# A change to a kernel

A Trainium2 kernel in Tile. Each change is traced through the code before it is run; then its result is given, and at the end why.

## The inputs

From the reference program:

~~~python
D_MODEL = 1024
BATCH = 1
SEQ = 512
DEPTH = 1
SSD_EXPAND = 2
SSD_D_INNER = SSD_EXPAND * D_MODEL
SSD_HEAD_DIM = 64
SSD_N_HEADS = SSD_D_INNER // SSD_HEAD_DIM
SSD_N_GROUPS = 4
SSD_D_STATE = 128
SSD_CONV = 4
SSD_CHUNK = 128
SSD_CONV_DIM = SSD_D_INNER + 2 * SSD_N_GROUPS * SSD_D_STATE
ATT_HEAD_DIM = 64
ATT_N_HEADS = D_MODEL // ATT_HEAD_DIM
ATT_N_KV = 4
ATT_WINDOW = 128
ATT_BLOCK = 128
ATT_SCALE = ATT_HEAD_DIM ** -0.5
ROPE_THETA = 500000.0
ROPE_DIM = ATT_HEAD_DIM // 4
MOE_N_GROUPS = 8
MOE_EXPERTS_PER_GROUP = 8
MOE_N_EXPERTS = MOE_N_GROUPS * MOE_EXPERTS_PER_GROUP
MOE_TOP_K = 2
MOE_D_FF = 256
MOE_BLOCK = 128
RMS_EPS = 1e-6
COL_Z = SSD_D_INNER
COL_XBC = SSD_CONV_DIM
COL_DT = SSD_N_HEADS
COL_Q = ATT_N_HEADS * ATT_HEAD_DIM
COL_K = ATT_N_KV * ATT_HEAD_DIM
COL_V = ATT_N_KV * ATT_HEAD_DIM
COL_GATE = D_MODEL
IN_COLS = COL_Z + COL_XBC + COL_DT + COL_Q + COL_K + COL_V + 2 * COL_GATE
DEPTH_2 = 2
N_META = 16
BLOCK_Q = 128
SB_HEADS = 16
EPS = 1e-6
def setup_inputs(seed=0):
    out = dict(first_inputs(seed))
    for name, value in second_inputs(seed + 1).items():
        if name != "x":
            out[name + "_2"] = value
    return out
def setup_inputs(seed=0):
    import zlib
    import numpy as np
    out = dict(_drawn_inputs(seed))
    spreads = {}
    factors = {'ssd_norm_g': 2.845,
     'q_norm_g': 8.0,
     'k_norm_g': 7.701,
     'sinks': 64.0,
     'b_router_group': 4.063,
     'b_router_expert': 4.328,
     'kv_norm_g_2': 2.823,
     'kv_k_norm_g_2': 6.59,
     'b_norm_g_2': 5.737,
     'b_q_norm_g_2': 5.703,
     'b_subln_g_2': 3.027}
    for name, (base, spread) in spreads.items():
        noise = np.random.default_rng([zlib.crc32(name.encode()), seed]).standard_normal(out[name].shape)
        drawn = base * np.exp(spread * noise) if base else spread * noise
        out[name] = __import__('jax').numpy.asarray(drawn.astype(out[name].dtype))
    for name, factor in factors.items():
        out[name] = (out[name] * factor).astype(out[name].dtype)
    return out
~~~

## The kernel

This version passes the check below. Parts that the changes do not touch are left out, as marked.

~~~python
import math
from contextlib import ExitStack, contextmanager
import numpy as np
import concourse.bass as bass
import concourse.tile as tile
from concourse import mybir
F32 = mybir.dt.float32
F32R = mybir.dt.float32r
BF16 = mybir.dt.bfloat16
I32 = mybir.dt.int32
AF = mybir.ActivationFunctionType
ALU = mybir.AluOpType
# ... lines 13 to 55 left out
class K:
# ... lines 57 to 61 left out
    def setup(self):
# ... lines 63 to 76 left out
        self.xs = ExitStack()
        self.xp = self.xs.enter_context(tc.tile_pool(name="xp", bufs=1, side="right"))
# ... lines 79 to 84 left out
    def S(self, dt=F32, name="s"):
        return self.act.tile([128, self.slot], dt, tag="s", bufs=self.NS, name=name)
# ... lines 87 to 113 left out
    def load_split(self, src, w, K=8, g=None):
        *_, W = self.split_steps(self.load(src, w), w, K, g)
        return W
    def split_steps(self, raw, w, K=8, g=None):
        h = self.st.tile([128, 2112], F32R, tag="wh", bufs=self.NSPL, name="wh")
        l = self.st.tile([128, 2112], F32R, tag="wl", bufs=self.NSPL, name="wl")
        n = 2 if g is None else K
        for i in range(n):
            x = slice(w // n * i, w // n * (i + 1))
            if g is None and self.pool_lo and i == 1:
                self.nc.scalar.activation(h[:, x], raw[:, x], AF.Copy)
                self.nc.gpsimd.tensor_tensor(l[:, x], raw[:, x], h[:, x].bitcast(F32), op=ALU.subtract)
# ... lines 126 to 133 left out
    def start_unit(self):
        self.unit = None
        if self.units:
# ... lines 137 to 139 left out
            h = self.st.tile([128, 2112], F32R, tag="wh", bufs=self.NSPL, name="wh")
            l = self.st.tile([128, 2112], F32R, tag="wl", bufs=self.NSPL, name="wl")
            def pieces():
                for i in range(0, w, w // 4):
                    x = slice(i, i + w // 4)
                    pin(self.nc.scalar.activation(h[:, x], raw[:, x], AF.Copy))
                    pin(self.nc.vector.tensor_tensor(l[:, x], raw[:, x], h[:, x].bitcast(F32), op=ALU.subtract))
# ... lines 147 to 151 left out
    def take(self):
        W, p = self.unit
# ... lines 154 to 156 left out
        return W
# ... lines 158 to 163 left out
    def split_to(self, h, l, src, scale=None):
        nc = self.nc
        if scale is None:
            nc.scalar.activation(h, src, AF.Copy)
            nc.vector.tensor_tensor(l, src, h.bitcast(F32), op=ALU.subtract)
        else:
            nc.scalar.activation(h, src, AF.Copy, scale=scale)
            nc.vector.scalar_tensor_tensor(l, src, scale, h.bitcast(F32), op0=ALU.mult, op1=ALU.subtract)
# ... lines 172 to 174 left out
    def mm3s(self, out, ah, al, bh, bl, K, step, start=True, stop=True):
        n = 3 * K
        i = 0
        for k in range(K):
            for a, b in ((ah, bh), (ah, bl), (al, bh)):
                self.mm(out, lhsT=a(k), rhs=b(k), start=start and i == 0, stop=stop and i == n - 1)
# ... lines 181 to 183 left out
    def mm(self, *a, **kw):
        self.nc.tensor.matmul(*a, **kw)
# ... lines 186 to 200 left out
    def evac(self, out, in_, scale=None):
        self.evac_n += 1
        if not self.evac_n % 2:
            self.nc.scalar.activation(out, in_, AF.Copy, scale=1.0 if scale is None else scale)
# ... lines 205 to 244 left out
    def block1_body(self):
# ... lines 246 to 301 left out
        for u in range(6):
            w = 264 if u < 4 else 256
            src = I["w_dq264"][u] if u < 4 else I["w_dq256"][u - 4]
            wh, wl = self.load_split(src, 8 * w)
            for t in range(4):
                p = self.PD()
                ts = slice(t * 128, (t + 1) * 128)
                self.mm3(p[:, :w], lambda k: hh[k][:, ts], lambda k: hl[k][:, ts], lambda k: wh[:, k], lambda k: wl[:, k])
# ... lines 310 to 358 left out
        for n in range(4):
            wh, wl = self.load_split(I["w_out"][n], 2048)
# ... lines 361 to 363 left out
            for t in range(4):
                ts = slice(t * 128, (t + 1) * 128)
                p = self.PD()
                self.mm3(p[:, :256], lambda k: mh[k][:, ts], lambda k: ml[k][:, ts], lambda k: wh[:, k], lambda k: wl[:, k])
# ... lines 368 to 402 left out
    def norm2(self, t, x2, N):
        nc = self.nc
        s, r = N["s"][:, t], N["r"][:, t]
        rows = slice(t * 128, (t + 1) * 128)
# ... lines 407 to 417 left out
    def h2_split(self, N, t0, t1):
        nc = self.nc
        for t in range(t0, t1):
            for h in N["h2"][t]:
# ... lines 422 to 424 left out
                x = nc.scalar.activation(hi, h, AF.Copy)
                if t == 3:
                    self.pin(x)
                nc.gpsimd.tensor_tensor(lo, h, hi.bitcast(F32), op=ALU.subtract)
    def logits(self, t, x2, N):
        nc = self.nc
        hT = []
        for i in range(2):
# ... lines 433 to 436 left out
            (nc.scalar.activation(hT[i], p, AF.Copy) if i else nc.vector.tensor_copy(hT[i], p))
# ... lines 438 to 456 left out
    def router(self):
# ... lines 458 to 494 left out
        self.PV.tensor_tensor(e, gl, bc(gm, 8), op=ALU.subtract)
        self.PV.tensor_tensor(e2, v2, v1, op=ALU.subtract)
# ... lines 497 to 555 left out
    def moe(self):
# ... lines 557 to 559 left out
        with pool(name="mt", bufs=1) as self.mt, pool(name="mr", bufs=1) as self.mr, pool(name="mp", bufs=1) as self.mp:
# ... lines 561 to 591 left out
            for e in range(64):
# ... lines 593 to 617 left out
                if e == 1:
                    self.full = nc.values_load(self.mxi[0:1, 0:1], min_val=0, max_val=512,
                                               skip_runtime_bounds_check_because="a token goes to an expert once at most")
# ... lines 621 to 628 left out
                if e == 59:
                    self.h2 = None
                    self.xs.close()
# ... lines 632 to 642 left out
                    x2 = [self.cb.tile([128, 2048], F32, name="x2a"), self.st_tile("wl")]
# ... lines 644 to 646 left out
                if e == 60:
# ... lines 648 to 650 left out
                    for k in range(8):
                        nc.scalar.activation(hT[k][:, 0:16], pm[:, k * 16:(k + 1) * 16], AF.Copy)
                    self.last_rows()
                if e == 61:
                    ys = []
                    for t in range(4):
                        ys.append(self.st_tile(("raw", "raw", "wh", "raw")[t]))
# ... lines 658 to 662 left out
                    for t in range(4):
                        for i in range(2):
                            c = slice(512 * i, 512 * i + 512)
# ... lines 666 to 677 left out
    def a_units(self):
        W = self.I["a_w_o"]
        return [(self.I["a_w_qkv"][i + hg], 2048, 8) for hg in range(4) for i in (0, 4, 8)] + [(W[u][:, :1280], 1280, 5) for u in range(4)] \
            + [(W[u][:, 1280:], 768, 3) for u in range(4)]
# ... lines 682 to 697 left out
    def expert_pair(self, hz, j):
# ... lines 699 to 701 left out
        for m in range(2):
# ... lines 703 to 707 left out
            c = slice(512 * m, 512 * m + 512)
            self.split_to(self.ysp[j][:, 0, c], self.ysp[j][:, 1, c], p, self.last_w[:, j:j + 1])
    def combine(self, hT, x2):
        nc = self.nc
        ps = {}
        def turn(k):
            ps[k] = self.P()
            for t in range(4):
                self.pin(nc.tensor.matmul(ps[k][:, 128 * t:128 * t + 128], lhsT=x2[t][:, k * 128:(k + 1) * 128], rhs=self.ident, start=t == 0, stop=False, skip_group_check=True))
        turn(0)
        turn(1)
        for k in range(8):
            p = ps.pop(k)
            for j in range(2):
                for x in range(2):
                    self.pin(nc.tensor.matmul(p, lhsT=self.ysp[j][:, x, k * 128:(k + 1) * 128], rhs=self.last_p[:, j], start=False, stop=j == 1 and x == 1, skip_group_check=True))
# ... lines 724 to 726 left out
    def group(self, g):
# ... lines 728 to 739 left out
        if not g:
            for k0 in (0, 4):
                pp = [self.P() for _ in range(2)]
                for t in range(4):
                    for k in range(k0, k0 + 4):
                        for j, x in enumerate(self.h2):
                            self.pin(nc.tensor.matmul(pp[k // 2 % 2][:, k % 2 * 256:k % 2 * 256 + 256], lhsT=x[2 * t + k // 4][:, k % 4 * 128:k % 4 * 128 + 128], rhs=perm[:, t],
                                                      start=t == 0 and j == 0 and k % 2 == 0, stop=t == 3 and j == 1, skip_group_check=True))
# ... lines 748 to 760 left out
    def overflow(self):
# ... lines 762 to 764 left out
        pa, tab, ph, pq, py, po = [self.P() for _ in range(6)]
# ... lines 766 to 769 left out
        S = 64 + CAP
        with tc.If(self.full > CAP):
            with tc.tile_pool(name="ov", bufs=1, side="right") as ov:
# ... lines 773 to 779 left out
                V.tensor_tensor(B, cum, nb, op=ALU.subtract)
# ... lines 781 to 820 left out
                n = nc.values_load(nbi[0:1, 0:1], min_val=0, max_val=NB, skip_runtime_bounds_check_because="1024 rows fill 1024 / CAP further blocks at most")
# ... lines 822 to 873 left out
    ring = [("raw", 3)] * 3 + [("wh", 2), ("wl", 2)] * 2 + [("mr", NMP)] * NMP
# ... lines 875 to 913 left out
    def expert_d(self, hT, e):
        nc, CAP = self.nc, self.CAP
        wd = self.moe_raw(e, 2)
        py = self.P()
# ... lines 918 to 922 left out
        nc.scalar.activation(y[0:CAP], py[0:CAP], AF.Copy)
        nc.vector.tensor_copy(y[64:64 + CAP], py[64:64 + CAP])
        self.scatter(y, self.idx[:, e:e + 1], 1)
    def sincos(self, posi):
# ... lines 927 to 938 left out
        for q, name in ((0.25, "cos"), (0.0, "sin")):
# ... lines 940 to 943 left out
            nc.vector.tensor_scalar(n, n, magic, None, op0=ALU.subtract)
# ... lines 945 to 953 left out
    def dt_prep(self, dq, dtb, alg):
# ... lines 955 to 961 left out
        nc.vector.scalar_tensor_tensor(nx, dt, 0.0, mx, op0=ALU.min, op1=ALU.subtract)
# ... lines 963 to 977 left out
        nc.vector.tensor_tensor(fl(dte), p2[:, :128], fl(ac), op=ALU.subtract)
# ... lines 979 to 986 left out
        at = self.S(name="acT")
        nc.vector.tensor_copy(at[0:32, :512], p3[0:32, :])
        self.acT = self.dr.tile([32, 512], F32, name="acT_d")
        nc.sync.dma_start(self.acT, at[0:32, :512])
# ... lines 991 to 1020 left out
        S = []
# ... lines 1022 to 1040 left out
    def swa_qk(self, dq, kd, kv, qc, kc, out):
# ... lines 1042 to 1053 left out
        for j in (2 * kv, 2 * kv + 1):
            p = turn(lambda t: dq[t][j // 4][:, j % 4 * 128:(j % 4 + 1) * 128])
            for par in range(2):
                s = self.S(F32R, name="qs")[:, :512]
                a, o = slice(64 * par, 64 * par + 64), slice(64 - 64 * par, 128 - 64 * par)
                nc.scalar.activation(s[a], p[a], AF.Copy, scale=qc[a])
                V.scalar_tensor_tensor(s[o], p[a], qc[a], s[a].bitcast(F32), op0=ALU.mult, op1=ALU.subtract)
# ... lines 1061 to 1063 left out
    def swa_scores(self, S, kv, n, mask, snk):
# ... lines 1065 to 1068 left out
        qs = slice(n * 128, (n + 1) * 128)
# ... lines 1070 to 1094 left out
        nc.vector.tensor_tensor(es.rearrange("p (a i) -> p a i", a=2), sk, mx2, op=ALU.subtract)
# ... lines 1096 to 1119 left out
    def swa_values(self, dq, kv, n, w):
        nc = self.nc
        qs = slice(n * 128, (n + 1) * 128)
# ... lines 1123 to 1136 left out
    def dense_x(self, conv, u0, u1, W=()):
# ... lines 1138 to 1156 left out
        for u in range(u0, u1):
            wh, wl = self.load_split(self.I["w_xbc"][u], 2048) if not W else W.pop(0)
            for i in range(2):
                ct = 2 * u + i
                ends.append((ct, self.conv_tile(wh, wl, i, conv[:, ct])))
# ... lines 1162 to 1167 left out
    def dense_z(self, u0, u1):
        nc = self.nc
        z_d = self.z_d
        for u in range(u0, u1):
            wh, wl = self.load_split(self.I["w_z"][u], 2048)
            for i in range(2):
                p = self.PD()
                cs = slice(i * 128, (i + 1) * 128)
                self.mm3(p, lambda k: wh[:, k, cs], lambda k: wl[:, k, cs], lambda k: self.hh[k][:, :512], lambda k: self.hl[k][:, :512])
# ... lines 1177 to 1181 left out
    def dense_g(self):
        nc = self.nc
        gate_d = self.gate_d
        for which in range(2):
            for n in range(4):
                wh, wl = self.load_split(self.I["w_gate_in"][4 * which + n], 2048)
                for t in range(4):
                    ts = slice(t * 128, (t + 1) * 128)
                    p = self.PD()
                    self.mm3(p[:, :256], lambda k: self.hh[k][:, ts], lambda k: self.hl[k][:, ts], lambda k: wh[:, k], lambda k: wl[:, k])
# ... lines 1192 to 1196 left out
    def attn_out(self, ya):
# ... lines 1198 to 1210 left out
        for n in range(4):
            wh, wl = self.load_split(self.I["w_attn_out"][n], 2048)
            for t in range(4):
# ... lines 1214 to 1217 left out
                ts = slice(t * 128, (t + 1) * 128)
                p = self.PD()
                self.mm3(p[:, :256], lambda k: oh[k][:, ts], lambda k: ol[k][:, ts], lambda k: wh[:, k], lambda k: wl[:, k])
                cs = slice((n % 2) * 256, (n % 2 + 1) * 256)
                nc.vector.scalar_tensor_tensor(ya[t][n // 2][:, cs], th[t][:, cs], 1.0, p[:, :256], op0=ALU.add, op1=ALU.mult)
                yield 1
    def ssd_out(self, g, st, acc):
        nc = self.nc
        yh, yl, rg = st["yh"], st["yl"], st["rg"]
        for n in range(2):
            wh, wl = self.load_split(self.I["w_ssd_out"][2 * g + n], 2048)
            wh = wh.rearrange("p (k a) c -> p k (a c)", a=2)
            wl = wl.rearrange("p (k a) c -> p k (a c)", a=2)
            for t in range(4):
                ts = slice(t * 128, (t + 1) * 128)
                p = self.PD()
                self.mm3(p, lambda k: yh[k][:, ts], lambda k: yl[k][:, ts], lambda k: wh[:, k], lambda k: wl[:, k], K=4)
# ... lines 1235 to 1242 left out
    def rope(self, t3, f, t):
# ... lines 1244 to 1248 left out
        nc.vector.tensor_tensor(t1, a, b, op=ALU.subtract)
# ... lines 1250 to 1283 left out
    def rope_g(self, q, f, x, n):
# ... lines 1285 to 1289 left out
        nc.vector.tensor_tensor(t1, a, b, op=ALU.subtract)
        nc.vector.tensor_tensor(t2, d, e, op=ALU.add)
    def conv_tile(self, wh, wl, i, cw):
        nc = self.nc
        p = self.PD()
        cs = slice(i * 128, (i + 1) * 128)
        self.mm3(p, lambda k: wh[:, k, cs], lambda k: wl[:, k, cs], lambda k: self.hh[k][:, :512], lambda k: self.hl[k][:, :512])
        x = self.S(name="cx")
        nc.gpsimd.memset(x[:, 0:3], 0.0)
        nc.scalar.activation(x[:, 3:515], p, AF.Copy)
# ... lines 1300 to 1310 left out
    def ssd(self, dskT, sgT, acc, ya, fills):
        todo = norm = None
        G, bc = self.ssd_load(0), self.ssd_bc(0, 0)
        for g in range(4):
            for c in range(4):
# ... lines 1316 to 1334 left out
                if todo is not None:
                    yield from self.ssd_b(*todo)
# ... lines 1337 to 1341 left out
        yield from self.ssd_b(*todo)
        self.last_norm = self.ssd_norm(3, todo[2], sgT)
    def ssd_load(self, g):
        nc = self.nc
        BT, CT, Bk = self.S(name="BT"), self.S(name="CT"), self.S(name="Bk")
        xs = [self.S(name="xs") for _ in range(4)]
        nc.sync.dma_start(BT[:, :512], self.xbc_d[16 + g])
        nc.sync.dma_start(CT[:, :512], self.xbc_d[20 + g])
        for i in range(4):
            nc.sync.dma_start(xs[i][:, :512], self.xbc_d[4 * g + i])
        nc.sync.dma_start(Bk[:, :512], self.bk_d[g])
        return dict(BT=BT, CT=CT, Bk=Bk, xs=xs, prev=None)
# ... lines 1354 to 1360 left out
    def ssd_a(self, g, c, G):
        nc, sm = self.nc, self.sm
        js = slice(8 * g, 8 * g + 8)
        bc8 = lambda t: t.unsqueeze(2).to_broadcast([128, 8, 64])
        v8 = lambda t: t.rearrange("p (j d) -> p j d", d=64)
        ct = slice(c * 128, (c + 1) * 128)
        A = {}
        p = self.P()
        for i in range(4):
            nc.tensor.transpose(p[:, i * 128:(i + 1) * 128], G["xs"][i][:, ct], self.ident)
# ... lines 1371 to 1380 left out
    def ssd_m(self, g, c, hf, G, A):
        nc = self.nc
        ct = slice(c * 128, (c + 1) * 128)
# ... lines 1384 to 1386 left out
        for j in range(4):
            jj = 8 * g + 4 * hf + j
            nc.vector.tensor_scalar(m[:, j * 128:(j + 1) * 128], bc[:, j * 128:(j + 1) * 128],
                                    self.acum[:, c, jj:jj + 1], 0.0, op0=ALU.subtract, op1=ALU.min)
# ... lines 1391 to 1398 left out
    def ssd_b(self, g, c, G, A, dskT):
        nc = self.nc
        js = slice(8 * g, 8 * g + 8)
        ct = slice(c * 128, (c + 1) * 128)
        v8 = lambda t: t.rearrange("p (j d) -> p j d", d=64)
        prev, xdt = G["prev"], A["xdt"]
        py = self.P()
# ... lines 1406 to 1414 left out
        if c < 3:
# ... lines 1416 to 1418 left out
            if prev is None:
                nc.scalar.activation(new, pst, AF.Copy)
# ... lines 1421 to 1424 left out
        for i in range(4):
            x = G["xs"][i][:, ct]
            nc.vector.scalar_tensor_tensor(x, x, dskT[:, 4 * g + i:4 * g + i + 1],
                                           py[:, i * 128:(i + 1) * 128], op0=ALU.mult, op1=ALU.add)
    def ssd_norm(self, g, G, sgT):
# ... lines 1430 to 1432 left out
        for i in range(4):
            y = G["xs"][i][:, :512]
# ... lines 1435 to 1465 left out
    def block2_body(self, hT):
# ... lines 1467 to 1472 left out
        with self.tc.tile_pool(name="wtp", bufs=1) as self.wtp:
            hT, N = self.layer_b(N, gcol["b_norm_g"], gcol["kv_norm_g"], gcol["mlp_g1"])
        self.mlp(hT, N, 1)
    def norm_begin(self, g, d=None, cols=(0, T2)):
        return {"g": g, "d": d, "xs": ([], []), "acc": [None, None], "cols": slice(*cols)}
# ... lines 1478 to 1491 left out
    def norm_split(self, N, k, h):
# ... lines 1493 to 1496 left out
        N["xs"][0].append(xh)
        N["xs"][1].append(xl)
# ... lines 1499 to 1501 left out
        c = N["cols"]
        acc = N["acc"][0]
        V.tensor_tensor(acc[:, c], acc[:, c], N["acc"][1][:, c], op=ALU.add)
        y = None
        if row:
            v, y, t = self.S(name="rmv"), self.S(name="rb"), self.S(name="rmt")
            for a, b in self.H:
                p = self.P()
                nc.tensor.matmul(p[:, :b - a], lhsT=self.ones, rhs=acc[:, a:b], start=True, stop=True)
                V.tensor_scalar(v[:, a:b], p[:, :b - a], 1.0 / D, EPS, op0=ALU.mult, op1=ALU.add)
            nc.scalar.activation(y, v, AF.Ln)
            nc.scalar.activation(y, y, AF.Exp, scale=-0.5)
            V.tensor_tensor(t, y, y, op=ALU.mult)
            V.scalar_tensor_tensor(t, v, -0.5, t, op0=ALU.mult, op1=ALU.mult)
            V.scalar_tensor_tensor(y, t, 1.5, y, op0=ALU.add, op1=ALU.mult)
        n = len(tiles)
        pc = self.P()
        ss = sm.tile([128, 5], F32, tag="rmss", bufs=2, name="rmss")[:, :n]
        rc = sm.tile([128, 5], F32, tag="rmrc", bufs=2, name="rmrc")[:, :n]
        V.memset(ss, 1.0)
        for i, (a, b) in enumerate(tiles):
            nc.tensor.matmul(pc[0:b - a, i:i + 1], lhsT=acc[:, a:b], rhs=self.ones[:, 0:1], start=True, stop=True)
        full = [i for i, (a, b) in enumerate(tiles) if b - a == 128]
        V.tensor_copy(ss[:, full[0]:full[-1] + 1], pc[:, full[0]:full[-1] + 1])
        for i, (a, b) in enumerate(tiles):
            if i not in full:
                V.tensor_copy(ss[0:b - a, i:i + 1], pc[0:b - a, i:i + 1])
        self.rsqrt(rc, ss, 1.0 / D, n)
        return y, rc
    def proj_T(self, W, xs, i, spans, done):
        wh, wl = W
        xh, xl = xs
        cs = slice(i * 128, (i + 1) * 128)
        for a, b in spans:
            p = self.PD()
            for x, _ in enumerate(self.mm3s(p[:, :b - a], lambda k: wh[:, k, cs], lambda k: wl[:, k, cs], lambda k: xh[k][:, a:b], lambda k: xl[k][:, a:b], 8, 4)):
                if x:
                    done((a, b), p[:, :b - a])
                else:
                    self.tick()
                yield 0.5
    def proj_tok(self, *a):
        for _ in self.proj_tok_s(*a):
            pass
    def proj_tok_s(self, W, xs, tile_, done):
        wh, wl = W
# ... lines 1548 to 1557 stand in the diff
        h_d = self.H_d("h_d")
        N = self.norm_begin(g, h_d)
        for k in range(8):
            self.norm_tile(N, k, hT[k])
        self.pin_unit = True
        xs = list(N["xs"])
        self.o_d = self.dr.tile([2, 8, 128, 528], F32, name="o_d")
        r = {}
        def late():
            r["k"], r["c"] = self.norm_end(N, self.KB)
            r["q"] = self.S(name="rq")
# ... lines 1569 to 1574 stand in the diff
        heads = [(hg, j) for hg in range(4) for j in range(4)]
        with self.in_order("tensor"):
            fills = [self.qkv(hg, xs, r, sets[hg]) for hg in (1, 2, 3)]
            self.o67 = []
            self.zt = [self.zero_tail(i) for i in range(2)]
            o = [], []
            def loads(k0, k1, to=None):
                for k in range(k0, k1):
                    for x, y in zip(o, self.load_o(k, None if to is None else to[2 * k:2 * k + 2])):
                        x.append(y)
                    yield 0.2
            def need(hg, what):
                while what not in sets[hg]:
                    if next(fills[0], None) is None:
                        fills.pop(0)
            def begin(t):
                if t == 11:
                    raw = self.st.tile([128, 2112], F32R, tag="raw", bufs=self.NRAW, name="ohl").rearrange("p (a c) -> p a c", a=4)
                    to = [self.hp.tile([128, T2], F32R, tag="h", bufs=8, name="ohl") for _ in range(4)] + [raw[:, x] for x in range(4)]
                    fills.insert(0, loads(0, 4, to))
                if t == 12:
                    fills.insert(0, loads(4, 5))
                if t == 13:
                    self.rest(fills)
                    xs.clear()
                    r.clear()
                    fills[:] = [self.out_early(h_d, ho, o)]
                sets[3]["late"] = t >= 14
            self.weave(self.sb_steps(sets, heads, need, begin), fills, .79)
            self.rest(fills)
        o = self.o67
        self.oT = None
        hT = [self.H8() for _ in range(8)]
        self.wide = 2
        N = self.norm_begin(g1)
        self.rest([self.out_proj(self.I["a_w_o"], 5, 8, [x[0] for x in o], [x[1] for x in o], ho["h"], self.H, 0, hT, N)])
        self.wide = 0
        return hT, N
    def load_o(self, k, to=None):
        o = [self.S(name="oTr") for _ in range(2)]
        for x in range(2):
            self.nc.sync.dma_start(o[x], self.o_d[x, k])
        return self.add_o(o, self.nc.vector, to)
    def add_o(self, o, eng, to=None):
        eng.tensor_tensor(o[0], o[0], o[1], op=ALU.add)
        if to is None:
# ... lines 1621 to 1623 left out
    def out_early(self, h_d, ho, o):
        ho["h"] = [self.unspill(h_d, k, self.SX(name="hS")) for k in range(8)]
        yield from self.out_proj(self.I["a_w_o"], 0, 5, *o, ho["h"], self.H, 0)
# ... lines 1627 to 1633 left out
    def out_proj(self, src, k0, k1, xh, xl, hT, spans, off, out=None, N=None):
        V = self.nc.vector
        for u in range(4):
            wh, wl = self.take() if self.unit is not None else self.load_split(src[u][:, 256 * k0:256 * k1], 256 * (k1 - k0), k1 - k0)
            for i in range(2):
                h = hT[2 * u + i]
                d = (out or hT)[2 * u + i]
                cs = slice(i * 128, (i + 1) * 128)
                for a, b in spans:
                    p = self.PD()[:, :b - a]
                    for x, _ in enumerate(self.mm3s(p, lambda k: wh[:, k, cs], lambda k: wl[:, k, cs], lambda k: xh[k][:, a:b], lambda k: xl[k][:, a:b], k1 - k0, (k1 - k0 + 1) // 2)):
# ... lines 1645 to 1651 left out
    def qkv(self, hg, xs, r, out, late=None):
        for nm, base in (("q", 0), ("k", 4)):
            W = self.take()
            out[nm] = []
            for i in range(2):
                t = self.H8(nm + "T")
                out[nm].append(t)
                def done(s, p):
                    if r:
                        self.nc.vector.tensor_tensor(t[:, s[0]:s[1]], p, r[nm][:, s[0]:s[1]], op=ALU.mult)
                    else:
                        self.evac(t[:, s[0]:s[1]], p)
                yield from self.proj_T(W, xs, i, self.H, done)
# ... lines 1665 to 1669 left out
        W = self.take()
        v = [self.S(F32R, name="v")[:, :512].rearrange("p (h x d) -> p x h d", h=4, x=2) for _ in self.KB]
        rc = r["c"]
        for b, tl in enumerate(self.KB):
            n = tl[1] - tl[0]
            def done(p):
                h, l = [v[b][0:n, x] for x in range(2)]
                self.split_to(h, l, p.rearrange("p (h d) -> p h d", h=4), rc[0:n, b:b + 1])
            self.proj_tok(W, xs, tl, done)
# ... lines 1679 to 1686 left out
    def sb_split(self, S, j):
        nc = self.nc
        a, o = slice(64 * (j % 2), 64 * (j % 2) + 64), slice(64 - 64 * (j % 2), 128 - 64 * (j % 2))
# ... lines 1690 to 1693 left out
        nc.scalar.activation(qs[a], q[a], AF.Copy)
        nc.gpsimd.tensor_tensor(qs[o], q[a], qs[a].bitcast(F32), op=ALU.subtract)
        yield
        nc.scalar.activation(ks[a], k[a], AF.Copy)
        nc.scalar.activation(ks[o], k[a], AF.Copy)
        nc.gpsimd.tensor_tensor(kl[a], k[a], ks[a].bitcast(F32), op=ALU.subtract)
# ... lines 1700 to 1707 left out
    def sb_steps(self, sets, heads, need, begin):
        L, LW, LT, LV = 2, 1, 2, 2
        todo = {}
        def at(s, order, f, *a):
# ... lines 1712 to 1722 left out
        while s < 3 * len(heads) or any(x >= s for x in todo):
# ... lines 1724 to 1726 left out
            if t < len(heads):
# ... lines 1728 to 1734 left out
                at(s, 0, self.sb_scores, S, j, ((3,), (2,), (1, 0))[i])
                at(s + LW, 3, self.sb_weights, S, (j, (3, 2, 1)[i]))
                at(s + 2 + L, 2, turn, S, j, i, part)
                at(s + 2 + L + LV, 1, values, S, heads[t], i, part)
                if j == 0 and i == 1:
                    at(s, 0.5, self.sb_scores_last, S)
                    at(s + LW, 3, self.sb_weights, S, "last")
                    at(s + 1 + LT, 2.5, self.sb_turn_last, S)
                    at(s + 1 + LT + LV, 1.5, values_last, S, hg)
                    at(s + 2 + LT + LV, 0.8, self.sb_values_end, S)
# ... lines 1745 to 1753 left out
    def sb_scores(self, S, j, tiles):
# ... lines 1755 to 1757 left out
        at = []
        for i in tiles:
            n, m = 128 * (i + 1), max(128 * (i + 1), 256)
            q = slice(128 * i, 128 * i + 128)
            self.mm(p[:, c:c + m], lhsT=qs[:, q], rhs=ks[:, 0:m], start=True, stop=False)
            self.mm(p[:, c:c + m], lhsT=qs[:, q], rhs=kl[:, 0:m], start=False, stop=True)
            at.append((c, c + n))
# ... lines 1765 to 1771 left out
        self.sb_soft(S, (j, tiles[0]), z, c, at)
    def sb_soft(self, S, key, z, n, at):
# ... lines 1774 to 1776 left out
        nc.vector.tensor_scalar(d[:, :n], z[:, :n], 40.0, 0.0, op0=ALU.subtract, op1=ALU.max)
        nc.scalar.activation(t[:, :n], t[:, :n], AF.Exp)
        nc.scalar.activation(t[:, :n], t[:, :n], AF.Ln, bias=1.0)
        S["z", key] = z, t, d, n, at
    def sb_weights(self, S, key):
        nc = self.nc
        z, t, d, n, at = S.pop(("z", key))
        for a, b in at:
            r = [self.back(x[:, a:b]) for x in (d, t)]
            nc.vector.tensor_tensor_scan(r[0], r[1], r[0], 0.0, op0=ALU.add, op1=ALU.add)
        nc.gpsimd.tensor_tensor(z[:, :n], z[:, :n], d[:, :n], op=ALU.subtract)
# ... lines 1788 to 1793 left out
    def sb_scores_last(self, S):
        nc = self.nc
        p, p2 = self.P(), self.P()
        for x, c0, c1 in ((p, 0, 512), (p2, 512, 528)):
            for j in range(4):
                a = slice(64 * (j % 2), 64 * (j % 2) + 64)
                self.mm(x[32 * j:32 * j + 32, 0:c1 - c0], lhsT=S["q"][j // 2][a, 496:528], rhs=S["k"][j // 2][a, c0:c1], start=True, stop=True)
        z = self.S(name="zs")
        nc.vector.tensor_tensor(z[:, 512:528], p2[:, 0:16], self.c[:, C_SBL:C_SBL + 16], op=ALU.add)
        nc.scalar.activation(z[:, 0:512], p, AF.Copy)
        self.sb_soft(S, "last", z, 528, [(0, 528)])
    def sb_parts(self, p, h, l):
        self.nc.scalar.activation(h, p, AF.Copy)
        self.nc.vector.tensor_tensor(l, p, h.bitcast(F32), op=ALU.subtract)
    def sb_turn(self, S, j, i):
        p = self.P()
        T = lambda c, w, k: self.nc.tensor.transpose(p[:, 128 * c:128 * c + 128], w[:, 128 * k:128 * k + 128], self.ident)
        if i < 2:
            if i:
                w3, w2 = S.pop(("w", (j, 3))), S.pop(("w", (j, 2)))
            else:
                w3, w2 = S["w", (j, 3)], S["w", (j, 2)]
            T(0, w3, 2 * i)
            T(1, w2, 2 * i)
            T(2, w3, 2 * i + 1)
# ... lines 1819 to 1835 left out
    def sb_values(self, S, head, i, part):
# ... lines 1837 to 1842 left out
        oc = slice(0, 256) if i == 2 else slice(256, 512)
        for x in range(2):
            b = 2 * (i == 1) + x
            vv = S["v"][b][:, :, j]
            c = slice(256 * x, 256 * x + 256)
            self.mm(o[:, oc], lhsT=vv, rhs=zh[:, c], start=i != 1 and not x, stop=False, skip_group_check=True)
            self.mm(o[0:64, oc], lhsT=vv[:, 0], rhs=zl[:, c], start=False, stop=i > 0 and x == 1, skip_group_check=True)
# ... lines 1850 to 1854 left out
        if h > 9:
            r = slice(64 * (h % 2), 64 * (h % 2) + 64)
# ... lines 1857 to 1883 left out
    def sb_values_last(self, S):
# ... lines 1885 to 1887 left out
        for b, (k0, k1) in enumerate(self.KB):
            nk = k1 - k0
            c = 128 * (b % 4)
            self.mm(p, lhsT=part[b][0:nk, c:c + 128], rhs=S["v"][b][0:nk].rearrange("p x h d -> p h x d"), start=not b, stop=b == 4)
        o = self.S(name="o16w")[:, :512]
        nc.scalar.activation(o, p, AF.Copy)
# ... lines 1894 to 1902 left out
    def mlp(self, hT, N, layer):
# ... lines 1904 to 1907 left out
        xs = N["xs"]
# ... lines 1909 to 1913 left out
        for c in range(4):
            hid = ([], [])
            for u in range(4):
                W = self.load_split(I["mlp_w_in"][layer, 4 * c + u], 2048)
                for i in range(2):
# ... lines 1919 to 1922 left out
                    def done(s, p):
                        a, b = s[0] - off, s[1] - off
                        nc.scalar.activation(r[:, a:b], p, AF.Relu)
                        V.scalar_tensor_tensor(r[:, a:b], p, 0.0, r[:, a:b], op0=ALU.max, op1=ALU.mult)
                    for _ in self.proj_T(W, xs, i, spans, done):
# ... lines 1928 to 1947 left out
            if c == 3:
                del xs
            for u in range(4):
                W = self.load_split(I["mlp_w_out"][layer, 4 * c + u], 2048, 4 if last else 8)
                if last:
# ... lines 1953 to 1955 left out
                    for t in range(4):
                        ts = slice(128 * t, 128 * t + 128)
                        self.mm3(out[t], lambda k: hid[0][4 * x + k][:, ts], lambda k: hid[1][4 * x + k][:, ts], lambda k: W[0][:, k], lambda k: W[1][:, k],
# ... lines 1959 to 1964 left out
                else:
                    for i in range(2):
                        k = 2 * u + i
                        d, h = acc[k], hT[k]
                        def done(s, p):
                            x = slice(*s)
                            if c == 0:
                                self.evac(d[:, x], p)
                            elif c < 3:
                                V.tensor_tensor(d[:, x], p, d[:, x], op=ALU.add)
                            else:
                                V.tensor_tensor(d[:, x], p, r2[:, x], op=ALU.mult)
                        for _ in self.proj_T(W, hid, i, spans, done):
                            pass
                        if c == 2:
                            nc.gpsimd.tensor_tensor(d, d, r2, op=ALU.mult)
                            nc.gpsimd.tensor_tensor(h, h, d, op=ALU.add)
                        if c == 3:
                            V.tensor_tensor(h, h, d, op=ALU.add)
                            self.norm_tile(N1, k, h)
        self.wide = 0
        return N1
    XT = [(0, 16)] + [(16 + 128 * i, 144 + 128 * i) for i in range(4)]
    def layer_b(self, N, bg, kvg, g1):
        nc, I = self.nc, self.I
        V = nc.vector
        xs, h_d = N["xs"], N["d"]
        r = {}
        def late():
            r["c"] = rc = self.norm_end(N, self.XT, False)[1]
            r["c2"] = self.sm.tile([128, 5], F32, name="rc2")
            V.scalar_tensor_tensor(r["c2"], rc, 1.0 / 64, rc, op0=ALU.mult, op1=ALU.mult)
        lam, sg = self.lam_cols()
        kg = self.rope_gain(I["kv_k_g"], 1.0, "kvkg")
        qg = self.rope_gain(I["b_q_g"], 0.125, "bqg")
        qT = [self.H8("qT")[:, :512] for _ in range(8)]
        kT = [self.S(name="kT") for _ in range(8)]
        vt = [[None] * 2 for _ in range(5)]
        def q_half(half):
            tk = []
            prep = self.qk_prep(tk, self.XT[1:], half, r, qg, qT, 1, 16)
            return self.qk_proj(I["b_w_q"], half, xs, self.XT[1:], tk, bg, prep), prep
        def k_half(half, late=None):
            tk = []
            prep = self.qk_prep(tk, self.XT, half, r, kg, kT, 0, 0)
            return self.qk_proj(I["kv_w"], half, xs, self.XT, tk, kvg, prep, late), prep
        def both(a, b):
            for n, x in enumerate(a):
                if n % 2:
# ... lines 2014 to 2019 stand in the diff
        self.rest([both(proj, prep), both(self.v_tok(0, xs, r, vt, kvg), prep2)])
        proj, prep = k_half(1)
        proj2, prep2 = q_half(1)
        fills = [proj, both(proj2, prep), both(self.v_tok(1, xs, r, vt, kvg), prep2), self.v_tok(2, xs, r, vt, kvg),
                 self.v_tok(3, xs, r, vt, kvg)]
        names = list(fills)
        oh, ol = [], []
        ho = []
        def need(g):
            while g in fills:
                self.rest([fills.pop(0)])
        def out_early():
            for k in range(8):
                ho.append(self.unspill(h_d, k, self.H8() if k < 4 else self.SX(name="hS")))
            yield from self.out_proj(I["b_w_o"], 0, 4, oh, ol, ho, ((0, 256), (256, 512)), 16)
        def attn():
            todo, outs = [], []
            spare = []
            self.klz = self.kl_tiles([self.S(F32R, name="klz") for _ in range(4)])
            for _ in range(1):
                raw = self.st.tile([128, 2112], F32R, tag="raw", bufs=self.NRAW, name="ohl").rearrange("p (a c) -> p a c", a=4)[:, :, :512]
                spare += [(raw[:, 2 * i], raw[:, 2 * i + 1]) for i in range(2)]
            qk = {0: self.diff_split(qT[0], kT[0])}
            qT[0] = kT[0] = None
            yield 2
            def step():
                h, i, w = todo.pop(0)
                self.diff_T(h, i, w)
                if i == 3:
                    need(names[h // 2 + 1] if h // 2 else None)
                    outs.append(self.diff_out(h, vt, sg, oh, ol, spare))
                    next(outs[-1])
            def norm():
                if outs and next(outs[0], 1):
                    outs.pop(0)
# ... lines 2055 to 2060 stand in the diff
                    qk[h] = self.diff_split(qT[h], kT[h])
                    qT[h] = kT[h] = None
                for i in range(4):
                    todo.append((h, i, self.diff_scores(h, i, *qk[h], lam)))
                    if i == 1 and h not in (3, 7):
                        qk[h + 1] = self.diff_split(qT[h + 1], kT[h + 1])
                        qT[h + 1] = kT[h + 1] = None
                    yield 1.5 if h < 4 else 0.6
                    norm()
                    if len(todo) > 3:
                        step()
                del qk[h]
            self.klz = None
            while todo:
                step()
                yield 1.5
                norm()
            while outs:
                yield 1.5
                norm()
        self.weave(attn(), fills, None)
        self.rest(fills)
        hT = [ho[k] if k < 4 else self.H8() for k in range(8)]
        self.wide = 2
        N = self.norm_begin(g1, cols=(16, T2))
        self.rest([self.out_proj(I["b_w_o"], 4, 8, oh[4:], ol[4:], ho, ((0, 256), (256, 512)), 16, hT, N)])
        self.wide = 0
        return hT, N
    def v_tok(self, u, xs, r, vt, g):
        V = self.nc.vector
        rc = r["c"]
        W = self.load_split(self.I["kv_w"][4 + u], 2048, g=g)
        for b, tl in enumerate(self.XT):
            n = tl[1] - tl[0]
            if u % 2 == 0:
                vt[b][u // 2] = self.S(name="vt")[:, :512]
            def done(p):
                V.tensor_scalar(vt[b][u // 2][0:n, (u % 2) * 256:(u % 2) * 256 + 256], p, rc[0:n, b:b + 1], None, op0=ALU.mult)
            yield from self.proj_tok_s(W, xs, tl, done)
    def lam_cols(self):
        nc, sm, I = self.nc, self.sm, self.I
        V = nc.vector
        lp = self.S(name="lp")
        lp, pr = self.bc_row(I["b_lambda"], 256, "lp", lp[:, :256]), lp[:, 256:384].rearrange("p (a d) -> p a d", a=2)
        init = 0.8 - 0.6 * math.exp(-0.3)
# ... lines 2106 to 2111 left out
        V.tensor_tensor(lam, s[:, 0:1], s[:, 1:2], op=ALU.subtract)
# ... lines 2113 to 2116 left out
    def qk_proj(self, wsrc, half, xs, tiles, tk, g, prep, late=None):
# ... lines 2118 to 2120 left out
        for u in range(2):
            W = self.load_split(wsrc[2 * half + u], 2048, g=g)
            for b, tl in enumerate(tiles):
                n = tl[1] - tl[0]
                def done(p):
                    self.evac(tk[b][0:n, u * 256:u * 256 + 256], p)
                yield from self.proj_tok_s(W, xs, tl, done)
# ... lines 2128 to 2161 left out
    def diff_split(self, q, k):
# ... lines 2163 to 2166 left out
        for m in range(2):
            a, o = slice(64 * m, 64 * m + 64), slice(64 - 64 * m, 128 - 64 * m)
            nc.scalar.activation(qs[m][a, :512], q[a], AF.Copy)
            nc.gpsimd.tensor_tensor(qs[m][o, :512], q[a], qs[m][a, :512].bitcast(F32), op=ALU.subtract)
            nc.scalar.activation(ks[m][a], k[a], AF.Copy)
            nc.scalar.activation(ks[m][o], k[a], AF.Copy)
            nc.gpsimd.tensor_tensor(kl[m][a], k[a], ks[m][a].bitcast(F32), op=ALU.subtract)
        return qs, ks, kl
    kln = 0
    def diff_scores(self, h, i, qs, ks, kl, lam):
# ... lines 2177 to 2179 left out
        spans = [(0, L)] if L <= 512 else [(0, 256), (256, L)]
        mask = self.c[:, C_DIFF:C_DIFF + 128]
        ns = len(spans)
        mx = sm.tile([128, 2, 2], F32, tag="dmx", bufs=3, name="dmx")
        ds = sm.tile([128, 2, 2], F32, tag="dds", bufs=3, name="dds")
        nm = sm.tile([128, 2], F32, tag="dnm", bufs=3, name="dnm")
        dd = sm.tile([128, 2], F32, tag="ddd", bufs=3, name="ddd")
        ps = {}
        for x, (a, b) in enumerate(spans):
            e = max(b, a + 256)
            for m in range(2):
                p = ps[m, x] = self.P()
                self.mm(p[:, :e - a], lhsT=qs[m][:, i * 128:(i + 1) * 128], rhs=ks[m][:, a:e], start=True, stop=False)
                self.mm(p[:, :e - a], lhsT=qs[m][:, i * 128:(i + 1) * 128], rhs=kl[m][:, a:e], start=False, stop=True)
            for m in range(2):
                p = ps[m, x]
                if b == L:
                    V.tensor_tensor(p[:, b - a - 128:b - a], p[:, b - a - 128:b - a], mask, op=ALU.add)
                V.tensor_reduce(mx[:, m, x:x + 1], p[:, :b - a], axis=AX.X, op=ALU.max)
        if ns == 2:
            V.tensor_reduce(nm, mx, axis=AX.X, op=ALU.max, negate=True)
        else:
            V.tensor_scalar(nm, mx[:, :, 0], -1.0, None, op0=ALU.mult)
        pr = [(self.SX if h >= 5 else self.S)(name="pr") for _ in range(2)]
        for m in range(2):
            for x, (a, b) in enumerate(spans):
                nc.scalar.activation(pr[m][:, a:b], ps[m, x][:, :b - a], AF.Exp, bias=nm[:, m:m + 1], accum_out=ds[:, m, x:x + 1])
        if ns == 2:
            V.tensor_reduce(dd, ds, axis=AX.X, op=ALU.add)
            V.reciprocal(dd, dd)
        else:
            V.reciprocal(dd, ds[:, :, 0])
        V.tensor_tensor(dd[:, 1:2], dd[:, 1:2], lam, op=ALU.mult)
        nc.gpsimd.tensor_scalar(pr[1][:, :L], pr[1][:, :L], dd[:, 1:2], None, op0=ALU.mult)
        V.scalar_tensor_tensor(pr[0][:, :L], pr[0][:, :L], dd[:, 0:1], pr[1][:, :L], op0=ALU.mult, op1=ALU.subtract)
        return pr[0]
    def diff_T(self, h, i, w):
        nc = self.nc
        if i == 0:
            self.wT = self.wtp.tile([128, 4, 512], F32, tag="wT", bufs=2, name="wT")
            self.wm = self.S(name="wm")
        qs = slice(i * 128, (i + 1) * 128)
        pt = self.P()
        pm = self.P()[0:16, 0:128] if i == 3 else pt[0:16, 384:512]
        nc.tensor.transpose(pm, w[:, 0:16], self.ident)
        for j in range(i + 1):
# ... lines 2226 to 2237 stand in the diff
        o = self.S(name="oo")[:, :512]
        nc.scalar.activation(sq, p, AF.Square)
        nc.scalar.activation(o, p, AF.Copy)
        yield
        pn = self.P()
        nc.tensor.matmul(pn, lhsT=self.ones, rhs=sq, start=True, stop=True)
        r = self.S(name="orr")[:, :512]
        t = self.S(name="ort")[:, :512]
        V.tensor_scalar(sq, pn, 1.0 / 128, EPS, op0=ALU.mult, op1=ALU.add)
        nc.scalar.activation(r, sq, AF.Ln)
        nc.scalar.activation(r, r, AF.Exp, scale=-0.5)
        yield
        nc.scalar.activation(t, r, AF.Square)
        V.scalar_tensor_tensor(t, sq, -0.5, t, op0=ALU.mult, op1=ALU.mult)
        V.scalar_tensor_tensor(r, t, 1.5, r, op0=ALU.add, op1=ALU.mult)
        nc.gpsimd.tensor_tensor(r, o, r, op=ALU.mult)
        yield
        hh, hl = spare.pop(0) if spare else [self.S(F32R, name=x)[:, :512] for x in ("oh", "ol")]
        nc.scalar.activation(r, r, AF.Copy, scale=sg)
        nc.scalar.activation(hh, r, AF.Copy)
        nc.gpsimd.tensor_tensor(hl, r, hh.bitcast(F32), op=ALU.subtract)
        oh.append(hh)
        ol.append(hl)
def units(w, width=256):
    K, N = w.shape
    return np.ascontiguousarray(
        w.reshape(K // 128, 128, N // width, width).transpose(2, 1, 0, 3)).reshape(N // width, 128, -1)
def layout(i):
    a = {}
    f = lambda n: np.asarray(i[n])
    w = f("w_in")[0]
    c = np.cumsum([0, 2048, 3072, 32, 1024, 256, 256, 1024, 1024])
    dq = w[:, c[2]:c[6]]
    a["consts"] = make_consts()
    a["x"] = np.ascontiguousarray(f("x")[0])
    a["positions"] = np.ascontiguousarray(f("positions")[0].reshape(4, 128).T)
    col = lambda v: np.ascontiguousarray(v.reshape(-1, 128).T)
    a["norm1_g"] = col(f("norm1_g")[0])
    a["conv"] = np.ascontiguousarray(
        np.concatenate([f("conv_w")[0], f("conv_b")], 0).reshape(5, 24, 128).transpose(2, 1, 0))
    a["d_skipT"] = col(np.repeat(f("d_skip")[0], 64))
    a["ssd_gT"] = col(f("ssd_norm_g")[0])
    a["dt_bias"] = f("dt_bias")[0]
    a["a_log"] = f("a_log")[0]
    a["qk_g"] = np.concatenate([f("q_norm_g")[0], f("k_norm_g")[0]])
    a["sinks"] = f("sinks")[0]
# ... lines 2284 to 2328 left out
def kernel(**inputs):
    import concourse.bacc as _bacc
    from concourse.bass_utils import run_bass_kernel_spmd as _run
# ... lines 2332 to 2340 left out
~~~

## The check

Each version is built for the chip and then run in the instruction-level simulator with its race detector on. The run must end, and the outputs must be finite and agree with the reference within bounds. A version can fail by a data race, a semaphore race, a deadlock, NaN or inf, wrong values, a read of memory that it has not written, or a refusal by the build. The simulator fills memory that was never written with NaN and refuses most reads of bytes that still belong to an earlier tile. Tile gives a tile its slot at its first write; tiles of one tag take their slots in the order in which the code first writes them, while other ready work may be reordered; a deadlock over slots is found when the kernel is built. The race detector takes semaphore waits and drains, with what follows from them, as order. Queue order serves between TensorE's matmuls and transposes, except in the row-tile case below; on another engine it does not order a compute instruction's write after an earlier compute instruction's read, whatever the distance. It also counts as data races, when nothing orders them, two engines on one PSUM bank and 32-partition quadrant, reads included; two matmuls from different row tiles of one tiling mode into one bank and quadrant; and two Pool instructions in which different Q7 cores both read or both write the same 16 partitions, the cores being counted from each operand's start partition. A wait on an engine's compute instruction covers its earlier compute instructions. Most reads of SBUF or PSUM bytes last written under another tensor's name are refused, padding included.

## Change 1, to the kernel above

~~~diff
--- before.py
+++ after.py
@@ -1548,10 +1548,32 @@
         xh, xl = xs
         a, b = tile_
         p = self.PD()
+        if b - a == 16:
+            yield from self.proj_16(W, p, done)
+            return
         for x, _ in enumerate(self.mm3s(p[0:b - a, :256], lambda k: xh[k][:, a:b], lambda k: xl[k][:, a:b], lambda k: wh[:, k], lambda k: wl[:, k], 8, 4)):
             if x:
                 done(p[0:b - a, :256])
             yield 0.5
+    def stack_16(self, xs, a):
+        t = self.S(F32R, name="x16")[:, :512].rearrange("p (k c) -> p k c", k=8)
+        self.nc.gpsimd.memset(t.bitcast(F32), 0.0)
+        for k in range(8):
+            for i in range(2):
+                self.nc.gpsimd.tensor_copy(t[:, k, 32 * i:32 * i + 16], xs[i][k][:, a:a + 16].bitcast(F32))
+        self.x16 = t
+    def proj_16(self, W, p, done):
+        wh, wl = W
+        for k in range(8):
+            self.mm(p[0:64, :256], lhsT=self.x16[:, k], rhs=wh[:, k], start=k == 0, stop=False, skip_group_check=True)
+            self.mm(p[0:16, :256], lhsT=self.x16[:, k, 0:16], rhs=wl[:, k], start=False, stop=k == 7, skip_group_check=True)
+            if k == 3:
+                yield 0.35
+        s = self.S(name="s16")[0:16, :256]
+        self.nc.scalar.activation(s, p[32:48, :256], AF.Copy)
+        self.nc.vector.tensor_tensor(s, s, p[0:16, :256], op=ALU.add)
+        done(s)
+        yield 0.35
     KB = [(0, 128), (128, 256), (256, 384), (384, 512), (512, 528)]
     def layer_a(self, hT, g, g1):
         V = self.nc.vector
@@ -1569,6 +1591,7 @@
             V.tensor_scalar(r["q"], r["k"], 0.125, None, op0=ALU.mult)
         sets = [{"late": False} for _ in range(4)]
         self.klz = self.kl_tiles([self.la.tile([128, T2], F32R, tag="kl", bufs=2, name="klz") for _ in range(2)])
+        self.stack_16(xs, 512)
         self.rest([self.qkv(0, xs, r, sets[0], late)])
         del hT, N
         ho = {}
@@ -2014,6 +2037,7 @@
                     next(b, None)
                 yield x
             yield from b
+        self.stack_16(xs, 0)
         proj, prep = k_half(0, late)
         self.rest([proj])
         proj, prep2 = q_half(0)
@@ -2055,6 +2079,9 @@
                     if len(oh) == 4:
                         fills.append(out_early())
             for h in range(8):
+                if h == 0:
+                    self.vt3 = self.wtp.tile([128, 512], F32R, name="vt3")[0:80]
+                    nc.gpsimd.memset(self.vt3.bitcast(F32), 0.0)
                 if h == 4:
                     need(names[2])
                 if h not in qk:
@@ -2226,12 +2253,22 @@
             nc.tensor.transpose(pt[:, j * 128:(j + 1) * 128], w[:, 16 + 128 * j:144 + 128 * j], self.ident)
         nc.scalar.activation(self.wm[0:16, qs], pm, AF.Copy)
         nc.scalar.activation(self.wT[:, 0:i + 1, qs], pt[:, :128 * (i + 1)].rearrange("p (j q) -> p j q", q=128), AF.Copy)
+    def stack_3(self, out, x, at):
+        a, b, c = [slice(y, y + 16) for y in at]
+        for y in (a, b):
+            self.nc.scalar.activation(out[y], x, AF.Copy)
+        self.nc.gpsimd.tensor_tensor(out[c], x, out[a].bitcast(F32), op=ALU.subtract)
     def diff_out(self, h, vt, sg, oh, ol, spare):
         nc = self.nc
         V = nc.vector
         hs = slice((h % 4) * 128, (h % 4) * 128 + 128)
         p = self.P()
-        nc.tensor.matmul(p, lhsT=vt[0][h // 4][0:16, hs], rhs=self.wm[0:16, :512], start=True, stop=False)
+        if h % 4 == 0:
+            self.stack_3(self.vt3, vt[0][h // 4][0:16], (0, 64, 32))
+        w3 = self.S(F32R, name="wm3")[0:80, :512]
+        nc.gpsimd.memset(w3.bitcast(F32), 0.0)
+        self.stack_3(w3, self.wm[0:16, :512], (0, 32, 64))
+        nc.tensor.matmul(p, lhsT=self.vt3[:, hs], rhs=w3, start=True, stop=False)
         for j in range(4):
             nc.tensor.matmul(p[:, 128 * j:512], lhsT=vt[1 + j][h // 4][:, hs], rhs=self.wT[:, j, 128 * j:512], start=False, stop=j == 3)
         sq = self.S(name="osq")[:, :512]
~~~

### Trace

1. Hunks in order.
 - `proj_tok_s`: a 16-row tile now goes to `proj_16`.
 - `stack_16`: fills an "s"-tag F32R tile, 8 blocks of 64 columns, from `xs`.
 - `proj_16`: 16 matmuls into one `PD` bank, rows 0:64 and 0:16, then an "s" tile `s16`.
 - `layer_a`: calls `stack_16(xs, 512)`; `layer_b`: calls `stack_16(xs, 0)`.
 - `attn`: at h == 0 makes `vt3` in `wtp` (80 partitions, 512 columns) and zeroes it.
 - `stack_3` and `diff_out`: build `vt3` at h % 4 == 0 and `wm3` for each head, and replace a K=16 matmul by a K=80 one.

2. `stack_16` indices. For k=0, i=0 the copy fills `t[:, 0, 0:16]` with the high part; i=1 fills `t[:, 0, 32:48]` with the low part. k=7 fills columns 448:464 and 480:496 of 512. The memset covers the rest, so columns 16:32 and 48:64 of each block are zero. Both Pool operands start at partition 0, so core c always serves its own 16 partitions. The bytes read, columns 512:528 in `layer_a` and 0:16 in `layer_b`, match `KB[4]` and `XT[0]`. The indices are sound.

3. `proj_16` arithmetic. k=0: `start=True` on `p[0:64, :256]` clears bits in quadrants 0 and 1, then writes high·wh in rows 0:16 and low·wh in rows 32:48. The next matmul goes to `p[0:16]` with `start=False`. Does it add? The Trainium skill's PSUM page says that a matmul without first_mm adds where the bit is set, and the write just before set it on these columns. It adds high·wl. k=3 and k=7 run alike. The last `stop` is on rows 0:16 only, with `skip_group_check=True`; the PSUM page says last_mm has no observable effect. The sum of rows 0:16 and 32:48 is the three-term product.

4. `proj_16` evacuation. ScalarE reads `p[32:48]` into `s[0:16]`; VectorE adds `s` and `p[0:16]`, one PSUM input and one SBUF input, both at quadrant 0. `s` is written before it is read. `done(s)` then gets a `[16, 256]` operand: `split_to` takes its rearranged view, `tensor_scalar` and `evac` take it flat. Legal in all three callers.

5. Slots of tag "s". `self.x16` keeps one slot for long, and `s16` and `wm3` take short ones. Could the slots run out? `NS` and many users stand in left-out lines, so the total cannot be formed; this stays a modest open risk. `vt3` adds 2 KiB per partition to `wtp`; that total cannot be formed either.

6. `stack_3` terms. `w3` at (0, 32, 64): high at 0:16, high at 32:48, low at 64:80. `vt3` at (0, 64, 32): high at 0:16, high at 64:80, low at 32:48. Row products: v-high·w-high, v-low·w-high, v-high·w-low. The remaining rows are zero by the memsets. Correct algebra.

7. Pool core order in `stack_3`. The memset of `w3[0:80]` writes rows 64:80 with core 4; the subtract into `out[c]`, counted from its own start partition, writes them with core 0. Does anything order them? The subtract reads `out[a]`, which ScalarE writes after the memset's bytes; the wait on that ScalarE instruction follows its wait on the memset. The chain orders the two. The same holds for `vt3` rows 32:48.

8. What does `stack_3(self.vt3, vt[0][h // 4][0:16], (0, 64, 32))` read? It takes all 512 columns of `vt[0][0]` at h = 0. The removed matmul read only `vt[0][h // 4][0:16, hs]`, 128 columns. Who writes the 512? `v_tok` writes `(u % 2) * 256 : +256` of `vt[b][u // 2]`: u=0 gives columns 0:256, u=1 gives 256:512. u=0 is completed by `self.rest([both(proj, prep), both(self.v_tok(0, ...), prep2)])` before `attn`. u=1 is inside `names[2]`, a fill.

9. Is `names[2]` complete when `diff_out(0)` starts? `step` runs `need(names[h // 2 + 1] if h // 2 else None)`. For h=0, h // 2 is 0, so `need(None)` forces nothing. `names[2]` is forced first at h=2, by `need(names[2])` there, or at the explicit `if h == 4`. So no printed line guarantees columns 256:512 at h=0.

10. Could the weave have got there anyway? A step is taken when `len(todo) > 3`. (0,0) is popped at the turn (h=0, i=3), and (0,3) at (h=1, i=2). By then `attn` has yielded 2, then 1.5 seven times: 12.5. The fills ahead of `v_tok(1)`: `k_half(1)` has 2 units of five tiles, four at 1.0 and one at 0.7, so 9.4; `q_half(1)` has 2 units of four tiles at 1.0, so 8. `v_tok(1)` needs at least 17.4 before its first tile starts. The body of `weave` is left out, but if yields are amounts of fill work, 12.5 falls short. The numbers agree with that reading: `attn` yields 2 + 16·1.5 = 26 before h=4, where `need(names[2])` expects all three fills about done, 22.1.

11. Consequence at h=0. `vt[0][0]` is an "s" tile whose slot was given at the u=0 write. ScalarE's `activation(out[y], x, AF.Copy)` reads rows 0:16, columns 256:512, before any write under this tile's name in program order. Tile can attach no dependency to a write traced later as if it came first; that later write is ordered after the read. The bytes are either never written or last written by an earlier tile in that slot, and the simulator refuses this.

12. At h=4 `need` does not force both halves either. `need(names[3])` completes `v_tok(2)`, columns 0:256 of `vt[0][1]`; columns 256:512 come from `v_tok(3)`, `names[4]`, forced only at h=6. Were the reads tolerated, heads 2 and 3 would use stale `vt3` columns, since it is refilled only at h % 4 == 0. That would be NaN or wrong values, but it is met after the refused read.

13. Remaining places. `vt3` is rewritten at h=4 after the PE reads of heads 0 to 3, which Tile's tracking orders. The K=80 matmul needs the full row span, as the K=128 ones do. `self.wm` is written by all four `diff_T` turns before `diff_out` reads it.

14. Weighing. The 512-column read of `vt[0][0]` at head 0 precedes the producer of its upper half, on the printed `need` logic and the yield counts. The slot count is only a possibility. The forecast is a refused read of bytes not yet written under that tile's name.

Verdict before the run: it reads memory that it has not written, or goes out of bounds (chance of passing: 6 in 100).

### Result

The version read memory that it had not written, or went out of bounds.

~~~text
RuntimeError: Attempt to read data for sbuf tensor vt_21077 (id: 2312) accessed memory that's potentially conflicting with
  - acc_16522 (line 86, 
~~~

## Trying a fix

Steps 8 to 11 found it: `vt_21077` is `vt[0][0]`, and the conflicting `acc_16522` is the earlier tile still under its unwritten columns 256:512. The message is cut after `line 86`. The repair must stack only columns that `need` guarantees, which also mends step 12's second half.

~~~diff
--- before.py
+++ after.py
@@ -2264,6 +2264,7 @@
         hs = slice((h % 4) * 128, (h % 4) * 128 + 128)
         p = self.P()
-        if h % 4 == 0:
-            self.stack_3(self.vt3, vt[0][h // 4][0:16], (0, 64, 32))
+        if h % 2 == 0:
+            x = slice(hs.start, hs.start + 256)
+            self.stack_3(self.vt3[:, x], vt[0][h // 4][0:16, x], (0, 64, 32))
         w3 = self.S(F32R, name="wm3")[0:80, :512]
         nc.gpsimd.memset(w3.bitcast(F32), 0.0)
~~~

Each even head now stacks the 256 columns that one `v_tok` unit wrote: heads 0, 2, 4 and 6 use units 0 to 3, each finished by step 8's `rest` or by `need`. Head h + 1 uses the other half of the same stack. No tile is added, so space stays as it built. Rewrites at heads 4 and 6 wait for matmuls of heads 0 to 3. A race or wrong value in the rest of the change could still have been hidden by the early stop. Chance of passing: 79 in 100.

The patched version passed the check.

The patched version passes, so the narrower stack removes the refused read; it was not run on a chip. It cures the fault: each copy reads only columns whose `v_tok` unit is already forced, with no `need` added. The same line serves heads 4 and 6, so no other place is left. It gives up stacking once per four heads: `vt3` is filled at four heads instead of two. The K=80 matmul and `proj_16` stay.

## Why change 1 failed

What decides the case is the check's rule that most reads of bytes last written under another tensor's name are refused. The message names a `vt` tile but neither its indices nor the reader. The patch changes only which columns of `vt[0][h // 4]` are stacked and when, and it passes, so the reader is in `stack_3`, likely its first activation copy at head 0.

The earlier code was protected by `vt[0][h // 4][0:16, hs]`, 128 columns of a half already forced.

By the code a chip would be harmed too: `vt3` is never refilled at head 2, so heads 2 and 3 would use stale values (not run).

The trace in hindsight. The cause was reached; steps 8 to 11 decided it, and the result and the passing patch agree with them. Recounted: 2 + 7·1.5 = 12.5 against 9.4 + 8 = 17.4; 22.1 with 4.7 for u=1; 26 before head 4; `names[3]` and `names[4]` forced at heads 4 and 6.

Step 10 rests on the left-out body of `weave` and on the unseen yields of `mm3s` and of the preps, as it partly says (`both` is printed); step 5 left the slot and `wtp` totals open. The patched version settles those two: with the same `x16`, `s16`, `wm3` and `vt3` it builds and runs. The same wide read at head 4, in step 12, is absent from it, since head 4 then reads only 0:256 and head 6 the rest.

To carry over. When a per-head slice read is hoisted into one wide read of a tile that is filled in halves by interleaved generators, check, wherever the wide read is made, that every half it covers has already been written at that point in program order.
